# A change to a kernel

A Trainium2 kernel in raw Bass. Each change is traced through the code before it is run; then its result is given, and at the end why.

## The inputs

From the reference program:

~~~python
D_MODEL = 2048
BATCH = 1
SEQ = 256
DEPTH = 1
D_MIX = D_MODEL
D_LRU = D_MIX // 2
D_RET = D_MIX - D_LRU
LRU_BLOCKS = 8
LRU_BLOCK_W = D_LRU // LRU_BLOCKS
CONV_W = 4
LRU_C = 8.0
RET_HEADS = 8
RET_HD = D_RET // RET_HEADS
CHUNK = 128
ROPE_BASE = 10000.0
D_FF = ((8 * D_MODEL + 3 * 256 - 1) // (3 * 256)) * 256
EPS = 1e-6
SPLITS = (D_LRU, 2 * D_LRU, 2 * D_LRU + D_RET, 2 * D_LRU + 2 * D_RET, 2 * D_LRU + 3 * D_RET)
D_IN = 2 * D_LRU + 4 * D_RET
GRID_W = 64
CTX_LEN = 256
D_SGU = D_MODEL // 4
SGU_HEADS = 4
SGU_HD = D_SGU // SGU_HEADS
SGU_CHUNK = 128
D_MLSTM = D_MODEL // 2
MLSTM_HEADS = 4
MLSTM_HD = D_MLSTM // MLSTM_HEADS
MLSTM_CHUNK = 128
QK_CONV = 3
D_POOL = D_MODEL // 4
POOL_WINDOWS = (2, 4, 8, 16)
POOL_GC = D_POOL // len(POOL_WINDOWS)
N_GATES = 2 * 2 * MLSTM_HEADS
OFF_U = 0
OFF_V = OFF_U + D_SGU
OFF_P = OFF_V + D_SGU
OFF_Q = OFF_P + D_POOL
OFF_O = OFF_Q + D_MLSTM
OFF_K = OFF_O + D_MLSTM
OFF_VM = OFF_K + D_MLSTM
OFF_G = OFF_VM + D_MLSTM
def setup_inputs(seed=0):
    out = dict(first_inputs(seed))
    for name, value in second_inputs(seed + 1).items():
        if name != "x":
            out[name + "_2"] = value
    return out
def setup_inputs(seed=0):
    import zlib
    import numpy as np
    out = dict(_drawn_inputs(seed))
    spreads = {}
    factors = {'ln1_w': 2.794,
     'conv_b': 3.105,
     'gate_a_b': 64.0,
     'gate_x_b': 55.733,
     'ret_gn_w': 6.287,
     'ln2_w': 3.99,
     'final_norm_w': 2.784,
     'ctx_2': 4.078,
     'c_ctx_2': 4.571,
     'ada_b_2': 2.953,
     'norm_mix_2': 4.089,
     'norm_ffn_2': 18.908,
     'sgu_norm_2': 8.0,
     'sgu_b_2': 4.675,
     'mlstm_norm_2': 42.419,
     'pool_scale_2': 3.384,
     'qk_conv_2': 3.285}
    for name, (base, spread) in spreads.items():
        noise = np.random.default_rng([zlib.crc32(name.encode()), seed]).standard_normal(out[name].shape)
        drawn = base * np.exp(spread * noise) if base else spread * noise
        out[name] = __import__('jax').numpy.asarray(drawn.astype(out[name].dtype))
    for name, factor in factors.items():
        out[name] = (out[name] * factor).astype(out[name].dtype)
    return out
~~~

## The kernel

This version passes the check below. Parts that the changes do not touch are left out, as marked.

~~~python
from contextlib import ExitStack
import numpy as np
import concourse.bass as bass
from concourse import mybir
ALU = mybir.AluOpType
ACT = mybir.ActivationFunctionType
AX = mybir.AxisListType
F32 = mybir.dt.float32
F32R = mybir.dt.float32r
U32 = mybir.dt.uint32
I32 = mybir.dt.int32
P = 128
NB = 2
T = NB * P
D = 2048
KT = D // P
EPS = 1e-6
CW = 512
CK = 4
CPT = KT // CK
SLOTS_W = 4
LEAD = 2
D_LRU = 1024
LB = D_LRU // P
CONV_W = 4
LRU_C = 8.0
HEADS = 8
W_IN_TILES = 6144 // CW
D_FF = 5632
FT = D_FF // CW
C_Q, C_V, C_G = 2048, 4096, 5120
D_SGU = 512
SH = 4
PW = (2, 4, 8, 16)
GRID_W = 64
MH = 4
MD = 256
MKT = MD // P
D_ML = MH * MD
MB = D_ML // P
O_U, O_V, O_P, O_Q, O_O, O_K, O_VM, O_G = 0, 512, 1024, 1536, 2560, 3584, 4608, 5632
W2_TILES = O_G // CW
CTX_TILES = 2 * D_ML // CW
NG = 16
VA = MD + 1
NKEY = 128
PH = 8
TOPK = 16
SLOTS = PH * TOPK
GATH = 8
GSTEP = 2 * GATH
LOWEST = -3.0e38
ADA_TILES = 6 * D // CW
ADA_STEP = 2
OUT_TILES = D // CW
FF_FIRST = "gggg" + "uauauaua" + "aaaa"
FF_STEP = "gggg" + "uauauaua" + "dadadaad"
FF_LAST = "aad" * 4
S_IN = 0
S_OUT = S_IN + W_IN_TILES * CPT
S_FFN = S_OUT + OUT_TILES * CPT
S_STEP = S_FFN + len(FF_FIRST)
S_LAST = S_STEP + (FT - 1) * len(FF_STEP)
S_CTX = S_LAST + len(FF_LAST)
S_IN2 = S_CTX + CTX_TILES * CPT
S_OUT2 = S_IN2 + W2_TILES * CPT
S_WQ = S_OUT2 + OUT_TILES * CPT
NCH = S_WQ + OUT_TILES * CPT
Q_IN = 0
Q_OUT = Q_IN + W_IN_TILES
Q_FFN = Q_OUT + OUT_TILES
Q_CTX = Q_FFN + 2 * FT
Q_IN2 = Q_CTX + CTX_TILES
Q_OUT2 = Q_IN2 + W2_TILES
Q_WQ = Q_OUT2 + OUT_TILES
COL, NCOL = {}, 0
# ... lines 77 to 84 left out
def lin(const, i=None, step=0):
    return const if i is None else i * step + const
def build(nc, a, out, until=99):
    with ExitStack() as ctx:
        sems = {}
        def sem(name):
            if name not in sems:
                sems[name] = ctx.enter_context(nc.semaphore(name))
            return sems[name]
        class Chain:
            def __init__(self, eng, name):
                self.eng, self.sem, self.n = eng, sem(name), 0
            def mark(self, ins):
                self.n += 1
                ins.then_inc(self.sem, 1)
            def sync(self):
                self.eng.wait_ge(self.sem, self.n)
            def __call__(self, ins):
                self.mark(ins)
                self.sync()
# ... lines 105 to 110 left out
        arena = ctx.enter_context(nc.sbuf_tensor("arena", [P, words], F32))
        arena_at = nc.lookup_mloc(arena).addr
        def view(name, where, off, shape, dt=F32):
            return nc.alloc_sbuf_tensor_at(name, [P] + shape, dt, offset=arena_at + 4 * (region[where] + off))
# ... lines 115 to 117 left out
        X = view("X", "X", 0, [NB, D])
        UH = view("UH", "UH", 0, [KT, T], F32R)
        UL = view("UL", "UL", 0, [KT, T], F32R)
        raw = view("raw", "RAW", 0, [SLOTS_W, CK * CW])
        WH = view("WH", "WH", 0, [SLOTS_W, CK * CW], F32R)
        WL = view("WL", "RAW", 0, [SLOTS_W, CK * CW], F32R)
        bank = [ctx.enter_context(nc.psum_tensor(f"bank{i}", [P, CW], F32)) for i in range(8)]
        ACC = [bank[0:2], bank[2:4]]
        DB = bank[4:8]
        ALLB = DB + bank[0:4]
        small_at = [0]
        def tiny(name, shape, dt=F32):
            n = int(np.prod(shape))
            v = view(name, "small", small_at[0], shape, dt)
            small_at[0] += -(-n // 8) * 8
            assert small_at[0] <= 512
            return v
        def col(name, j=0, n=1, rows=P):
            o, w = COL[name]
            assert j + n <= w
            return cols[0:rows, o + j:o + j + n]
# ... lines 139 to 153 left out
        XN = view("XN", "TMP", 0, [NB, D])
# ... lines 155 to 169 left out
        FH = view("FH", "P", 0, [CK, T], F32R)
        FL = view("FL", "P", 1024, [CK, T], F32R)
# ... lines 172 to 176 left out
        def half(j):
            return lambda b: Pin[:, b // 4, 1024 * j + (b % 4) * T:1024 * j + (b % 4 + 1) * T]
        def wide(j):
            return Pin[:, :, 1024 * j:1024 * (j + 1)]
# ... lines 181 to 195 left out
        P2 = view("P2", "P", 0, [NB, O_G])
        XN2 = view("XN2", "P", 0, [NB, D])
        l_pad = view("l_pad", "TMP", 4112, [MB, T + 2])
        l_v1 = view("l_v1", "TMP", 4112, [NB, MH, VA])
# ... lines 200 to 211 left out
        q_tok = view("q_tok", "P", 8192, [NB, D])
        q_t = view("q_t", "P", 4096, [2 * PH, T])
        key_s = view("key_s", "P", 8192, [NB, 2 * PH, NKEY])
        cand = view("cand", "TMP", 0, [PH, TOPK, TOPK])
        hot = view("hot", "TMP", 4096, [PH, TOPK, TOPK])
        top_v = view("top_v", "MISC", 0, [2 * PH, TOPK])
        top_i = view("top_i", "MISC", 256, [2 * PH, TOPK], U32)
        top_f = view("top_f", "MISC", 512, [2 * PH, TOPK])
        best_v = view("best_v", "MISC", 768, [PH, TOPK])
        best_i = view("best_i", "MISC", 896, [PH, TOPK], U32)
        pick_i = view("pick_i", "P", 4096, [SLOTS], U32)
        pick_f = view("pick_f", "P", 4096 + SLOTS, [SLOTS])
        exp_f = [view(f"exp_f{i}", "P", 4096 + SLOTS * (2 + i), [SLOTS]) for i in range(2)]
        soft = view("soft", "P", 4096 + SLOTS * 4, [PH])
        idx = view("idx", "P", 4096 + SLOTS * 5, [NB, SLOTS], U32)
        gate_w = view("gate_w", "P", 4096 + SLOTS * 7, [NB, SLOTS])
        dots = view("dots", "P", 4096 + SLOTS * 9, [NB, SLOTS])
        step_dots = view("step_dots", "P", 4096 + SLOTS * 11, [GSTEP])
        step_idx = view("step_idx", "P", 4096 + SLOTS * 12, [2, GATH], U32)
        v_sum = view("v_sum", "P", 8192, [2, D])
        nfin = view("nfin", "TMP", 0, [D])
        rows_g = view("rows_g", "RAW", 0, [GATH, D])
        gtok = tiny("gtok", [NB, NG])
        m_st = tiny("m_st", [2, 2 * NB + 1])
# ... lines 236 to 240 left out
        def lat_half(o):
            return lambda b: P2[:, b // 4, o + (b % 4) * T:o + (b % 4 + 1) * T]
# ... lines 243 to 265 left out
        def span(n):
            return slice(n * P, (n + 1) * P)
        def scan_ap(x, d, n):
            r = x[:, d, n * P:(n + 1) * P]
            return r if d == 0 else r[:, ::-1]
        def last_of(x, d, n):
            t = (n + 1) * P - 1 if d == 0 else n * P
            return x[:, d, t:t + 1]
        def hdim(x):
            return x[:, :].unsqueeze(2)
        block = ctx.enter_context(nc.Block())
        @block.sync
        def _(sp):
            sp.dma_start(cols[:, 0:NCOL], a["cols"]).then_inc(sem("cols_landed"), 16)
            sp.dma_start(ident[:, :], a["ident"]).then_inc(sem("ident_landed"), 16)
            def load_chunk(c, s):
                sp.dma_start(raw[:, s, :], a["wstream"][c]).then_inc(raw_landed[s], 16)
            for s in range(SLOTS_W):
                load_chunk(s, s)
            loads = [S_OUT, S_OUT, S_FFN, S_CTX, S_IN2, S_IN2, S_OUT2, S_OUT2, NCH, NCH]
            with sp.Fori(1, min(loads[min(until, 9)] + SLOTS_W, NCH) // SLOTS_W) as i:
                for s in range(SLOTS_W):
                    sp.wait_ge(split_used, lin(s + 1 - SLOTS_W, i, SLOTS_W))
# ... lines 289 to 298 left out
        def _(pool):
# ... lines 300 to 320 left out
            if until < 9:
                return
            for table, g0, b in (("u_tab", 0, 0), ("u_tab", SLOTS, 1), ("v_tab", 2 * SLOTS, 0), ("v_tab", 3 * SLOTS, 1)):
                if g0 < 2 * SLOTS:
                    pool.wait_ge(sem("idx_ready"), b + 1)
                with pool.Fori(0, SLOTS // GSTEP) as i:
                    for s in range(GSTEP):
                        if s % GATH == 0:
                            pool.tensor_copy(step_idx[:, s // GATH, :], idx[:, b, bass.ds(lin(s, i, GSTEP), GATH)]).then_inc(
                                sem("step_idx_ready"), 1)
                            pool.wait_ge(sem("step_idx_ready"), lin(g0 // GATH + s // GATH + 1, i, GSTEP // GATH))
                        pool.wait_ge(sem("row_used"), lin(g0 + s + 1, i, GSTEP))
                        pool.sem_inc(sem("gathers"), 1)
                        pool.indirect_dma_start(
                            out=rows_g[:, s % GATH, :], out_offset=None, in_=a[table],
                            in_offset=bass.IndirectOffsetOnAxis(ap=step_idx[:, s // GATH, s % GATH:s % GATH + 1], axis=0),
                        ).then_inc(sem(f"row_landed{s % GATH}"), 16)
        @block.tensor
        def _(pe):
# ... lines 340 to 353 left out
            def tile(n, q, par, i=None, per=0, qper=0):
                pe.wait_ge(acc_free_act, lin(q + 1, i, qper))
                pe.wait_ge(acc_free_dve, lin(q + 1, i, qper))
                for m in range(CPT):
                    products(n + m, ACC[par], m * CK, CK, i, per, UH, UL, first=m == 0, last=m == CPT - 1)
            def linear(n0, q0, tiles):
                with pe.Fori(0, tiles // 2) as i:
                    for par in range(2):
                        tile(n0 + CPT * par, q0 + par, (q0 + par) % 2, i, 2 * CPT, 2)
                if tiles % 2:
                    tile(n0 + CPT * (tiles - 1), q0 + tiles - 1, (q0 + tiles - 1) % 2)
            def turn(src, banks, name, wait=None, per_bank=4):
                for j, bk in enumerate(banks):
                    if wait:
                        wait(j)
                    for m in range(per_bank):
                        mm = pe.transpose(bk[:, m * P:(m + 1) * P], src(j, m), ident[:, :])
                    mm.then_inc(sem(name), 1)
            def norm_turned(rows, call, xn):
                pe.wait_ge(sem("xn_ready"), NB * (rows + 1))
                turn(lambda j, m: xn[:, m % 2, (2 * j + m // 2) * P:(2 * j + m // 2 + 1) * P], ALLB, "xn_turned")
            def u_ready(call):
                pe.wait_ge(sem("u_ready"), KT * (call + 1))
# ... lines 377 to 464 left out
            def turn_ff(i=None, nth=0):
                pe.wait_ge(sem("ff_ready"), lin(nth + 1, i, 1))
                for j in range(2):
                    for m in range(4):
                        k = 2 * j + m // 2
                        mm = pe.transpose(bank[2 + j][:, m * P:(m + 1) * P], ff[:, m % 2, k * P:(k + 1) * P], ident[:, :])
                mm.then_inc(sem("ff_turned"), 1)
            def ada_turned(i=None, nth=0):
                for t in range(ADA_STEP):
                    pe.wait_ge(sem("ada_rows_ready"), lin(ADA_STEP * nth + t + 1, i, ADA_STEP))
                    for j in range(CW // P):
                        mm = pe.matmul(ACC[0][t][:, 2 * j:2 * j + 2], ada_rows[0:4, t, j * P:(j + 1) * P],
                                       col("sel", 0, 2, rows=4), start=True, stop=True)
                    mm.then_inc(sem("ada_cols"), 1)
# ... lines 479 to 481 left out
            ada_turned()
            with pe.Fori(0, FT - 1) as i:
                step(FF_STEP, S_STEP, i, tile=1)
                ada_turned(i, 1)
# ... lines 486 to 490 left out
            def gates(s):
                g = DB[2]
                for b in range(NB):
                    for k in range(KT):
                        for part in (UH, UL):
                            mm = pe.matmul(g[:, b * NG:(b + 1) * NG], part[:, k, span(b)].bitcast(F32), wg[:, k, :],
                                           start=part is UH and k == 0, stop=part is UL and k == KT - 1)
                mm.then_inc(sem("gate_ps"), 1)
            def gate_rows(s):
                pe.wait_ge(sem("gtok_ready"), s + 1)
                for typ in range(2):
                    for d in range(2):
                        for b in range(NB):
                            mm = pe.matmul(DB[2 + typ][0:MH, d * T + b * P:d * T + (b + 1) * P],
                                           gtok[:, b, (2 * d + typ) * MH:(2 * d + typ + 1) * MH], ident[:, :], start=True,
                                           stop=True)
                mm.then_inc(sem("gate_rows_ps"), 1)
            def keys_turned(S):
                turn(lambda j, m: S.k_raw(m % 2, 2 * j + m // 2), bank[0:4], "k_turned")
                pe.wait_ge(sem("k_silu"), S.s + 1)
                for j in range(4):
                    for m in range(4):
                        mm = pe.transpose(bank[j][:, m * P:(m + 1) * P], S.kT(4 * (j % 2) + m)[:, span(j // 2)], ident[:, :])
                    mm.then_inc(sem("k_back"), 1)
# ... lines 515 to 530 left out
            def update(S, n):
                for h in range(MH):
                    pe.wait_ge(sem("vw_ready"), upd[0] * MH + h + 1)
                    for kt in range(MKT):
                        mm = pe.matmul(ALLB[2 * h + kt][:, 0:VA], S.k_tok(n, h * MD + kt * P, P), vw[:, h % 2, :], start=True,
                                       stop=True)
                    mm.then_inc(sem("state_ps"), 1)
                upd[0] += 1
                pe.wait_ge(sem("state_ready"), upd[0])
# ... lines 540 to 556 left out
            if until < 6:
                return
            norm_turned(4, 3, XN2)
            u_ready(3)
            linear(S_IN2, Q_IN2, W2_TILES)
# ... lines 562 to 584 left out
            L = streams[1]
# ... lines 586 to 604 left out
                def weights(h):
                    pe.matmul(DB[h % 2][:, 0:P], ident[0:MH, h:h + 1].to_broadcast([MH, P]), L.b[:, d, span(n)], start=True,
                              stop=False)
                    pe.matmul(DB[h % 2][:, 0:P], ident[:, :], mask[:, d, :], start=False, stop=True).then_inc(
                        sem("arg_ps"), 1)
# ... lines 610 to 632 left out
            def spread(column):
                for j in range(4):
                    for m in range(4):
                        mm = pe.matmul(DB[j][:, m * P:(m + 1) * P], column(4 * j + m).to_broadcast([P, P]), ident[:, :],
                                       start=True, stop=True)
                    mm.then_inc(sem("spread_ps"), 1)
# ... lines 639 to 643 left out
            pe.wait_ge(sem("spread_ready"), 8)
            norm_turned(5, 4, XN2)
            u_ready(4)
            spread(lambda k: sc_ffn[:, k:k + 1])
# ... lines 648 to 656 left out
            for b in range(NB):
                for hp in range(2 * PH):
                    mm = pe.matmul(ALLB[4 * b + hp // 4][:, (hp % 4) * NKEY:(hp % 4 + 1) * NKEY], q_t[:, hp, span(b)],
                                   keys[:, hp % 2, :], start=True, stop=True)
                    if hp % 4 == 3:
                        mm.then_inc(sem("key_ps"), 1)
        @block.scalar
        def _(act):
            chain = Chain(act, "act_chain")
            def hi(n, i=None, per=0):
                if i is None and n >= NCH:
                    return
                act.wait_ge(raw_landed[n % SLOTS_W], lin(16 * (n // SLOTS_W + 1), i, 16 * per // SLOTS_W))
                act.activation(WH[:, n % SLOTS_W, :], raw[:, n % SLOTS_W, :], ACT.Copy).then_inc(hi_ready, 1)
            def tile(n, evacuate, i=None, per=0):
                for m in range(CPT):
                    hi(n + LEAD + m, i, per)
                act.wait_ge(split_used, lin(n + CPT, i, per))
                evacuate()
            def linear(n0, q0, tiles, evacuate):
                pairs = tiles // 2
                last = n0 + tiles * CPT == NCH
                with act.Fori(0, pairs - last) as i:
                    for par in range(2):
                        tile(n0 + CPT * par, lambda: evacuate((q0 + par) % 2, lin(par, i, 2)), i, 2 * CPT)
                for t in range(2 * (pairs - last), tiles):
                    tile(n0 + CPT * t, lambda: evacuate((q0 + t) % 2, t))
            def to(dst, width):
                def evacuate(par, t):
                    act.activation(dst(t), ACC[par][0][:, 0:width], ACT.Copy).then_inc(acc_free_act, 1)
                return evacuate
            def nothing(par, t):
                act.sem_inc(acc_free_act, 1)
            def root(call):
                act.wait_ge(sem("ms_ready"), call + 1)
                act.activation(rms[:, :], ms[:, :], ACT.Sqrt).then_inc(sem("rms_ready"), 1)
            def norm_turned(rows, call, scale, bias=None):
                root(rows)
                for j in range(8):
                    act.wait_ge(sem("xn_turned"), 8 * call + j + 1)
                    for m in range(2):
                        k = 2 * j + m
                        src = ALLB[j][:, m * T:(m + 1) * T]
                        if bias is None:
                            ins = act.activation(UH[:, k, :], src, ACT.Copy, scale=scale(k))
                        else:
                            ins = act.activation(UH[:, k, :], src, ACT.Identity, scale=scale(k), bias=bias(k))
                        ins.then_inc(sem("uh_ready"), 1)
# ... lines 705 to 713 left out
            norm_turned(0, 0, lambda k: col("ln1", k))
            linear(S_IN, Q_IN, W_IN_TILES, to(lambda t: Pin[:, 0, bass.ds(t * CW, CW)], CW))
            if until < 2:
                return
# ... lines 718 to 785 left out
            def turned(i=None, nth=0):
                act.wait_ge(sem("ff_turned"), lin(nth + 1, i, 1))
                for k in range(CK):
                    act.activation(FH[:, k, :], bank[2 + k // 2][:, (k % 2) * T:(k % 2 + 1) * T], ACT.Copy).then_inc(
                        sem("ffh_ready"), 1)
            step(FF_FIRST, S_FFN)
            turned()
            with act.Fori(0, FT - 1) as i:
                step(FF_STEP, S_STEP, i, tile=1)
                turned(i, 1)
# ... lines 796 to 799 left out
            def pads(name, base, banks, pad, done):
                for j in range(4):
                    act.wait_ge(sem(name), base + j + 1)
                    act.activation(pad[:, 2 * j:2 * j + 2, 1:T + 1], banks[j][:, :].rearrange("p (b t) -> p b t", t=T),
                                   ACT.Copy).then_inc(sem(done), 1)
# ... lines 805 to 835 left out
            norm_turned(3, 2, lambda k: sc_mix[:, 1, k:k + 1], lambda k: modt[:, k, 1:2])
            linear(S_CTX, Q_CTX, CTX_TILES, to(lambda t: kv[:, 0, bass.ds(t * CW, CW)], CW))
            if until < 5:
                return
# ... lines 840 to 843 left out
            norm_turned(4, 3, lambda k: sc_mix[:, 0, k:k + 1], lambda k: modt[:, k, 0:1])
            linear(S_IN2, Q_IN2, W2_TILES, to(lambda t: P2[:, 0, bass.ds(t * CW, CW)], CW))
            if until < 7:
                return
# ... lines 848 to 863 left out
            L = streams[1]
# ... lines 865 to 876 left out
                def weights(h):
                    act.wait_ge(sem("arg_ps"), x + h + 1)
                    if x + h >= 2:
                        act.wait_ge(sem("num_ps"), x + h - 1)
                    act.activation(wb[:, h % 2, :], DB[h % 2][:, 0:P], ACT.Exp, bias=co[:, 0, d, n, h:h + 1]).then_inc(
                        sem("w_exp"), 1)
# ... lines 883 to 903 left out
            def spread(q, dst):
                for j in range(4):
                    act.wait_ge(sem("spread_ps"), 4 * q + j + 1)
                    act.activation(dst[:, j * CW:(j + 1) * CW], DB[j][:, :], ACT.Copy).then_inc(sem("spread_ready"), 1)
# ... lines 908 to 913 left out
            spread(3, sh_row)
            linear(S_WQ, Q_WQ, OUT_TILES, to(lambda t: q_tok[:, 0, bass.ds(t * CW, CW)], CW))
            act.wait_ge(sem("hf_ready"), NB)
            for j in range(8):
# ... lines 918 to 920 left out
            for j in range(8):
                act.wait_ge(sem("key_ps"), j + 1)
                act.activation(key_s[:, j // 4, 4 * (j % 4):4 * (j % 4) + 4, :],
                               ALLB[j][:, :].rearrange("p (b t) -> p b t", t=NKEY), ACT.Copy).then_inc(sem("key_s_ready"), 1)
            if until < 9:
                return
# ... lines 927 to 929 left out
            act.wait_ge(sem("dots_done"), 1)
            act.activation(dots[:, :, :], dots[:, :, :], ACT.Gelu_apprx_tanh).then_inc(sem("dots_gelu"), 1)
            act.dma_start(nfin[:, :], a["nfin"].partition_broadcast(P)).then_inc(sem("nfin_landed"), 16)
            for b in range(NB):
# ... lines 934 to 936 left out
        def _(dve):
            link = Chain(dve, "dve_chain")
            def lo(n, i=None, per=0):
                if i is None and n >= NCH:
                    return
                dve.wait_ge(hi_ready, lin(n + 1, i, per))
                dve.tensor_tensor(WL[:, n % SLOTS_W, :], raw[:, n % SLOTS_W, :], WH[:, n % SLOTS_W, :].bitcast(F32),
                                  ALU.subtract).then_inc(lo_ready, 1)
            def tile(n, evacuate, i=None, per=0):
                for m in range(CPT):
                    lo(n + LEAD + m, i, per)
                dve.wait_ge(split_used, lin(n + CPT, i, per))
                evacuate()
            def linear(n0, q0, tiles, evacuate):
                pairs = tiles // 2
                last = n0 + tiles * CPT == NCH
                with dve.Fori(0, pairs - last) as i:
                    for par in range(2):
                        tile(n0 + CPT * par, lambda: evacuate((q0 + par) % 2, lin(par, i, 2)), i, 2 * CPT)
                for t in range(2 * (pairs - last), tiles):
                    tile(n0 + CPT * t, lambda: evacuate((q0 + t) % 2, t))
            def to(dst, width):
                def evacuate(par, t):
                    dve.tensor_copy(dst(t), ACC[par][1][:, 0:width]).then_inc(acc_free_dve, 1)
                return evacuate
            def add_to_x(par, t):
                for b in range(NB):
                    x = X[:, b, bass.ds(t * CW, CW)]
                    ins = dve.tensor_tensor(x, ACC[par][b][:, :], x, ALU.add)
                ins.then_inc(acc_free_dve, 1)
            def norm_rows(call, x, xn):
                for b in range(NB):
                    link(dve.tensor_tensor_reduce(xn[:, b, :], x[:, b, :], x[:, b, :], 1.0, 0.0, ALU.mult, ALU.add,
                                                  ss[:, b:b + 1]))
                dve.tensor_scalar(ms[:, :], ss[:, :], 1.0 / D, EPS, ALU.mult, ALU.add).then_inc(sem("ms_ready"), 1)
                dve.wait_ge(sem("rms_ready"), call + 1)
                link(dve.reciprocal(rinv[:, :], rms[:, :]))
                for b in range(NB):
                    dve.tensor_scalar(xn[:, b, :], x[:, b, :], rinv[:, b:b + 1], None, ALU.mult).then_inc(
                        sem("xn_ready"), 1)
            def norm_turned(rows, call, x, xn, scale, bias=None):
                norm_rows(rows, x, xn)
                for k in range(KT):
                    src = ALLB[k // 2][:, (k % 2) * T:(k % 2 + 1) * T]
                    dve.wait_ge(sem("uh_ready"), KT * call + k // 2 * 2 + 2)
                    if bias is None:
                        ins = dve.scalar_tensor_tensor(UL[:, k, :], src, scale(k), UH[:, k, :].bitcast(F32), ALU.mult,
                                                       ALU.subtract)
                    else:
                        link(dve.tensor_scalar(mod_tmp[:, k % 2, :], src, scale(k), bias(k), ALU.mult, ALU.add))
                        ins = dve.tensor_tensor(UL[:, k, :], mod_tmp[:, k % 2, :], UH[:, k, :].bitcast(F32), ALU.subtract)
                    ins.then_inc(sem("u_ready"), 1)
# ... lines 989 to 1011 left out
            norm_turned(0, 0, X, XN, lambda k: col("ln1", k))
            linear(S_IN, Q_IN, W_IN_TILES, to(lambda t: Pin[:, 1, bass.ds(t * CW, CW)], CW))
            if until < 2:
                return
# ... lines 1016 to 1113 left out
            def up(i=None, nth=0):
                dve.wait_ge(acc_free_act, lin(Q_FFN + 2 + 2 * (nth + 1), i, 2))
                if i is not None:
                    dve.wait_ge(sem("ff_turned"), lin(nth, i, 1))
                for b in range(NB):
                    ins = dve.tensor_tensor(ff[:, b, :], ACC[1][b][:, :], ff_g[:, b, :], ALU.mult)
                ins.then_inc(sem("ff_ready"), 1)
                dve.sem_inc(acc_free_dve, 2)
            def turned(i=None, nth=0):
                for k in range(CK):
                    dve.wait_ge(sem("ffh_ready"), lin(CK * nth + k // 2 * 2 + 2, i, CK))
                    dve.tensor_tensor(FL[:, k, :], bank[2 + k // 2][:, (k % 2) * T:(k % 2 + 1) * T],
                                      FH[:, k, :].bitcast(F32), ALU.subtract).then_inc(sem("ffT_ready"), 1)
            def add_down(n, j, i=None, per=0):
                dve.wait_ge(split_used, lin(n + 1, i, per))
                for b in range(NB):
                    x = X[:, b, j * CW:(j + 1) * CW]
                    ins = dve.tensor_tensor(x, DB[2 * (j % 2) + b][:, :], x, ALU.add)
                ins.then_inc(sem("down_added"), 1)
            def step(kinds, n, i=None, tile=0):
                m = dict.fromkeys(kinds, 0)
                for p, kind in enumerate(kinds):
                    lo(n + LEAD + p, i, len(FF_STEP))
                    m[kind] += 1
                    if kind == "u" and m[kind] == CPT:
                        dve.wait_ge(split_used, lin(n + p + 1, i, len(FF_STEP)))
                        up(i, tile)
                    if kind == "d":
                        add_down(n + p, m[kind] - 1, i, len(FF_STEP))
            def modulation(i=None, nth=0):
                for t in range(ADA_STEP):
                    dve.wait_ge(sem("ada_cols"), lin(ADA_STEP * nth + t + 1, i, ADA_STEP))
                    w = CW // P
                    m = modt[:, bass.ds(lin(w * (ADA_STEP * nth + t), i, w * ADA_STEP), w), :]
                    dve.tensor_tensor(m, ACC[0][t][:, 0:2 * w].rearrange("p (j r) -> p j r", r=2), m, ALU.add).then_inc(
                        sem("mod_ready"), 1)
            step(FF_FIRST, S_FFN)
            turned()
            modulation()
            with dve.Fori(0, FT - 1) as i:
                step(FF_STEP, S_STEP, i, tile=1)
                modulation(i, 1)
# ... lines 1156 to 1174 left out
            def conv(S, dst, taps, padded, base):
                for j in range(4):
                    dve.wait_ge(sem(padded), base + (4 if S.lat else j + 1))
                    for tap in range(3):
                        for b in (2 * j, 2 * j + 1):
                            w, x = col("qkconv", tap * 2 * MB + taps + b), S.pad[:, b, tap:tap + T]
                            if tap == 0:
                                link.mark(dve.tensor_scalar(dst(b), x, w, None, ALU.mult))
                            else:
                                link.mark(dve.scalar_tensor_tensor(dst(b), x, w, dst(b), ALU.mult, ALU.add))
                        link.sync()
            def edges(S):
                for t in (0, T + 1):
                    link.mark(dve.memset(S.pad[:, :, t:t + 1], 0.0))
                link.sync()
            def gates(s):
                dve.wait_ge(sem("gate_ps"), s + 1)
                dve.tensor_copy(gtok[:, :, :], DB[2][:, 0:NB * NG].rearrange("p (b g) -> p b g", g=NG)).then_inc(
                    sem("gtok_ready"), 1)
# ... lines 1194 to 1225 left out
            def columns(S):
                dve.wait_ge(sem("cols_ps"), S.s + 1)
                for k in range(5) if S.lat else (1, 4):
                    w = 2 * NB * MH
                    link.mark(dve.tensor_copy(co[:, k, :, :, :].rearrange("p d n h -> p (d n h)"), DB[2][:, k * w:(k + 1) * w]))
                link.sync()
                dve.sem_inc(sem("co_ready"), 1)
            def ones(S):
                link.mark(dve.memset(S.v1[:, :, :, MD:VA], 1.0))
                for n in range(NB):
                    link.mark(dve.tensor_copy(S.v1[:, n, :, 0:MD], S.v(n).rearrange("p (h e) -> p h e", e=MD)))
                link.sync()
# ... lines 1238 to 1255 left out
            norm_turned(3, 2, ctx_x, ctx_n, lambda k: sc_mix[:, 1, k:k + 1], lambda k: modt[:, k, 1:2])
            linear(S_CTX, Q_CTX, CTX_TILES, to(lambda t: kv[:, 1, bass.ds(t * CW, CW)], CW))
            if until < 5:
                return
            C = streams[0]
# ... lines 1261 to 1275 left out
            if until < 6:
                return
            norm_turned(4, 3, X, XN2, lambda k: sc_mix[:, 0, k:k + 1], lambda k: modt[:, k, 0:1])
            linear(S_IN2, Q_IN2, W2_TILES, to(lambda t: P2[:, 1, bass.ds(t * CW, CW)], CW))
            gates(1)
            if until < 7:
# ... lines 1282 to 1308 left out
            L = streams[1]
            dve.wait_ge(sem("pool_y_ps"), len(PW))
            edges(L)
            qT = lat_half(O_Q)
            conv(L, qT, 0, "q_pad_ready", 0)
            dve.sem_inc(sem("q_conv"), 1)
            conv(L, L.kT, MB, "k_pad_ready", 4)
            dve.sem_inc(sem("k_conv"), 1)
            dve.wait_ge(acc_free_act, Q_OUT2 + 2)
            dve.wait_ge(acc_free_dve, Q_OUT2 + 2)
            ones(L)
            dve.sem_inc(sem("v1_ready"), 1)
            gate_rows(L)
            dve.wait_ge(sem("ml_scores"), 1)
            for j in range(2):
                link.mark(dve.tensor_copy(sc_t[:, 2 * j:2 * j + 2, :, :].rearrange("p h n t -> p (h n t)"), DB[j][:, :]))
            link.sync()
            dve.sem_inc(sem("sc_t_ready"), 1)
            columns(L)
            x = 0
            for step, d, n in L.steps:
                def weights(h):
                    dve.wait_ge(sem("w_exp"), x + h + 1)
                    dve.tensor_tensor(wb[:, h % 2, :], wb[:, h % 2, :], sc_t[:, h, n, :], ALU.mult).then_inc(sem("w_ready"), 1)
                weights(0)
                for h in range(MH):
                    if h + 1 < MH:
                        weights(h + 1)
                    dve.wait_ge(sem("inter_ready"), x + h + 1)
                    t = ml_t[:, h % 2, :]
                    link(dve.tensor_tensor(t, t, ACC[h % 2][0][:, 0:VA], ALU.add))
                    link(dve.scalar_tensor_tensor(den[:, 0:1], t[:, MD:VA], -1.0, t[:, MD:VA], ALU.mult, ALU.max))
                    link(dve.tensor_scalar(den[:, 0:1], den[:, 0:1], co[:, 3, d, n, h:h + 1], None, ALU.max))
                    link(dve.reciprocal(den[:, 1:2], den[:, 0:1]))
                    y = P2[:, n, O_K + h * MD:O_K + (h + 1) * MD]
                    if step == 0:
                        ins = dve.tensor_scalar(y, t[:, 0:MD], den[:, 1:2], None, ALU.mult)
                    else:
                        ins = dve.scalar_tensor_tensor(y, t[:, 0:MD], den[:, 1:2], y, ALU.mult, ALU.add)
                    ins.then_inc(sem("h_ready"), 1)
                x += MH
                dve.wait_ge(sem("h_ready"), x)
                if step == 0:
                    update(L, d, n)
            nh = [P, MH, MD]
            for n in range(NB):
                y = P2[:, n, O_K:O_K + D_ML]
                sq = P2[:, n, O_Q:O_Q + D_ML]
                link(dve.tensor_tensor(sq, y, y, ALU.mult))
                link(dve.tensor_reduce(l_ms[2][:, n * MH:(n + 1) * MH], sq.rearrange("p (h e) -> p h e", e=MD), AX.X, ALU.add))
            dve.tensor_scalar(l_ms[0][:, :], l_ms[2][:, :], 1.0 / MD, EPS, ALU.mult, ALU.add).then_inc(sem("ml_ms"), 1)
            dve.wait_ge(sem("ml_root"), 1)
            link(dve.reciprocal(l_ms[2][:, :], l_ms[1][:, :]))
            dve.wait_ge(sem("ml_gate"), 1)
            for n in range(NB):
                y = P2[:, n, O_K:O_K + D_ML]
                yh = y.rearrange("p (h e) -> p h e", e=MD)
                link(dve.tensor_tensor(yh, yh, l_ms[2][:, n * MH:(n + 1) * MH].unsqueeze(2).to_broadcast(nh), ALU.mult))
                link(dve.tensor_tensor(y, y, P2[:, n, O_O:O_O + D_ML], ALU.mult))
            dve.sem_inc(sem("ml_y_ready"), 1)
            for b in range(MB):
                dve.wait_ge(sem("yh2_ready"), 8 + b // 2 * 2 + 2)
                dve.scalar_tensor_tensor(UL[:, 4 + b, :], DB[b // 2][:, (b % 2) * T:(b % 2 + 1) * T], col("mlnorm", b),
                                         UH[:, 4 + b, :].bitcast(F32), ALU.mult, ALU.subtract).then_inc(sem("y2_ready"), 1)
            if until < 8:
                return
            def add_gated(par, t):
                for b in range(NB):
                    ins = dve.tensor_tensor(g_tmp[:, b, :], ACC[par][b][:, :], gb1[:, bass.ds(t * CW, CW)], ALU.mult)
                ins.then_inc(sem("gated"), 1)
                dve.wait_ge(sem("gated"), t + 1)
                for b in range(NB):
                    x = X[:, b, bass.ds(t * CW, CW)]
                    ins = dve.tensor_tensor(x, g_tmp[:, b, :], x, ALU.add)
                ins.then_inc(acc_free_dve, 1)
            dve.wait_ge(sem("spread_ready"), 8)
            linear(S_OUT2, Q_OUT2, OUT_TILES, add_gated)
            dve.wait_ge(acc_free_dve, Q_WQ + 2)
            norm_turned(5, 4, X, XN2, lambda k: sc_ffn[:, k:k + 1], lambda k: modt[:, 3 * KT + k, 0:1])
            linear(S_WQ, Q_WQ, OUT_TILES, to(lambda t: q_tok[:, 1, bass.ds(t * CW, CW)], CW))
            dve.wait_ge(sem("spread_ready"), 16)
            for b in range(NB):
                link(dve.tensor_tensor(XN2[:, b, :], XN2[:, b, :], sc_row[:, :], ALU.mult))
                link(dve.tensor_tensor(XN2[:, b, :], XN2[:, b, :], sh_row[:, :], ALU.add))
                dve.sem_inc(sem("hf_ready"), 1)
            if until < 9:
                return
            def top16(values, keep, pos):
                for r in range(2):
                    w = slice(8 * r, 8 * r + 8)
                    for v, k in zip(values, keep):
                        link.mark(dve.max(k[:, w], v))
                    link.sync()
                    for v, k, p in zip(values, keep, pos):
                        link.mark(dve.max_index(p[:, w], k[:, w], v))
                        if r == 0:
                            link.mark(dve.match_replace(v, k[:, w], v, LOWEST))
                    link.sync()
            def choose(b):
                dve.wait_ge(sem("key_s_ready"), 8)
                top16([key_s[:, b, hp, :] for hp in range(2 * PH)], [top_v[:, hp, :] for hp in range(2 * PH)],
                      [top_i[:, hp, :] for hp in range(2 * PH)])
                link.mark(dve.tensor_copy(top_f[:, :, :], top_i[:, :, :]))
                both = top_v[:, :, :].rearrange("p (h s) k -> p h s k", s=2)
                full = [P, PH, TOPK, TOPK]
                link(dve.tensor_tensor(cand[:, :, :, :], both[:, :, 0, :].unsqueeze(3).to_broadcast(full),
                                       both[:, :, 1, :].unsqueeze(2).to_broadcast(full), ALU.add))
                top16([cand[:, h, :, :].rearrange("p a b -> p (a b)") for h in range(PH)], [best_v[:, h, :] for h in range(PH)],
                      [best_i[:, h, :] for h in range(PH)])
                ranks = best_i[:, :, :].rearrange("p h k -> p (h k)")
                of = top_f[:, :, :].rearrange("p (h s) k -> p h s k", s=2)
                hots = hot[:, :, :, :].rearrange("p h j k -> p (h j) k")
                o = COL["iota"][0]
                for s in range(2):
                    op, by = (ALU.logical_shift_right, 4) if s == 0 else (ALU.bitwise_and, TOPK - 1)
                    link(dve.tensor_scalar(pick_i[:, :], ranks, by, None, op))
                    link(dve.tensor_copy(pick_f[:, :], pick_i[:, :]))
                    link(dve.tensor_tensor(hots, cols[:, o:o + TOPK].unsqueeze(1).to_broadcast([P, SLOTS, TOPK]),
                                           pick_f[:, :].unsqueeze(2).to_broadcast([P, SLOTS, TOPK]), ALU.is_equal))
                    link(dve.tensor_tensor(hot[:, :, :, :], hot[:, :, :, :], of[:, :, s, :].unsqueeze(2).to_broadcast(full),
                                           ALU.mult))
                    link(dve.tensor_reduce(exp_f[s][:, :], hots, AX.X, ALU.add))
                link(dve.scalar_tensor_tensor(pick_f[:, :], exp_f[0][:, :], float(NKEY), exp_f[1][:, :], ALU.mult, ALU.add))
                dve.tensor_copy(idx[:, b, :], pick_f[:, :]).then_inc(sem("idx_ready"), 1)
                w = gate_w[:, b, :].rearrange("p (h k) -> p h k", k=TOPK)
                dve.tensor_tensor(w, best_v[:, :, :], best_v[:, :, 0:1].to_broadcast([P, PH, TOPK]), ALU.subtract).then_inc(
                    sem("best_ready"), 1)
                dve.wait_ge(sem("soft_exp"), b + 1)
                link(dve.tensor_reduce(soft[:, :], w, AX.X, ALU.add))
                link(dve.reciprocal(soft[:, :], soft[:, :]))
                link(dve.tensor_tensor(w, w, soft[:, :].unsqueeze(2).to_broadcast([P, PH, TOPK]), ALU.mult))
            def landed(g0, s, i):
                dve.wait_ge(sem(f"row_landed{s % GATH}"), lin(16 * ((g0 + s) // GATH + 1), i, 16 * GSTEP // GATH))
            dve.sem_inc(sem("row_used"), GATH)
            for b in range(NB):
                choose(b)
            for b in range(NB):
                g0 = b * SLOTS
                with dve.Fori(0, SLOTS // GSTEP) as i:
                    for s in range(GSTEP):
                        landed(g0, s, i)
                        r = rows_g[:, s % GATH, :]
                        dve.tensor_tensor_reduce(r, r, XN2[:, b, :], 1.0, 0.0, ALU.mult, ALU.add,
                                                 step_dots[:, s:s + 1]).then_inc(sem("row_used"), 1)
                    dve.wait_ge(sem("row_used"), lin(GATH + g0 + GSTEP, i, GSTEP))
                    dve.tensor_copy(dots[:, b, bass.ds(i * GSTEP, GSTEP)], step_dots[:, :]).then_inc(sem("dots_kept"), 1)
                    dve.wait_ge(sem("dots_kept"), lin(b * SLOTS // GSTEP + 1, i, 1))
            dve.wait_ge(sem("dots_kept"), NB * SLOTS // GSTEP)
            dve.sem_inc(sem("dots_done"), 1)
            dve.wait_ge(sem("dots_gelu"), 1)
            link(dve.tensor_tensor(gate_w[:, :, :], gate_w[:, :, :], dots[:, :, :], ALU.mult))
            for b in range(NB):
                g0 = (NB + b) * SLOTS
                link(dve.memset(v_sum[:, :, :], 0.0))
                with dve.Fori(0, SLOTS // GSTEP) as i:
                    for s in range(GSTEP):
                        landed(g0, s, i)
                        dve.wait_ge(sem("row_used"), lin(GATH + g0 + s - 1, i, GSTEP))
                        v = v_sum[:, s % 2, :]
                        dve.scalar_tensor_tensor(v, rows_g[:, s % GATH, :], gate_w[:, b, bass.ds(lin(s, i, GSTEP), 1)], v,
                                                 ALU.mult, ALU.add).then_inc(sem("row_used"), 1)
                dve.wait_ge(sem("row_used"), GATH + g0 + SLOTS)
                v = v_sum[:, 0, :]
                link(dve.tensor_tensor(v, v, v_sum[:, 1, :], ALU.add))
                link(dve.tensor_tensor(v, v, gb2[:, :], ALU.mult))
                x = X[:, b, :]
                link(dve.tensor_tensor(x, x, v, ALU.add))
                link(dve.tensor_tensor_reduce(v_sum[:, 1, :], x, x, 1.0, 0.0, ALU.mult, ALU.add, ss[:, b:b + 1]))
                dve.tensor_scalar(ms[:, b:b + 1], ss[:, b:b + 1], 1.0 / D, EPS, ALU.mult, ALU.add).then_inc(sem("fin_ms"), 1)
                dve.wait_ge(sem("fin_root"), b + 1)
                link(dve.reciprocal(rinv[:, b:b + 1], rms[:, b:b + 1]))
                dve.wait_ge(sem("nfin_landed"), 16)
                dve.scalar_tensor_tensor(x, x, rinv[:, b:b + 1], nfin[:, :], ALU.mult, ALU.mult).then_inc(
                    sem("out_ready"), 1)
def tables():
    f = np.float32
    pos, half = np.arange(T, dtype=f), P // 2
    freq = (f(10000.0) ** (-np.arange(0, P, 2, dtype=f) / f(P))).astype(f)
    ang = pos[:, None] * freq[None, :]
    rope = np.stack([np.cos(ang), np.sin(ang)], 1).astype(f).reshape(NB, P, 2, half).transpose(1, 0, 2, 3)
    lg = np.log1p(-np.exp2(-5.0 - np.arange(HEADS, dtype=np.float64)))
    k = np.arange(P)
    diff = k[None, :] - k[:, None]
    decay = np.where(diff[:, None, :] >= 0, np.exp(lg[None, :, None] * np.maximum(diff, 0)[:, None, :]), 0.0) * P ** -0.5
    xi = np.exp(lg[None, :] * (k[:, None] + 1))
    zeta = np.exp(lg[None, :] * (P - 1 - k[:, None])) * P ** -0.5
    rows = T // GRID_W
    pool = np.zeros((P, len(PW), NB, T))
    for g, w in enumerate(PW):
        def box(n):
            i = np.arange(n)
            lo, hi = np.clip(i - w // 2, 0, n), np.clip(i - w // 2 + w, 0, n)
            return ((i[None, :] >= lo[:, None]) & (i[None, :] < hi[:, None])).astype(np.float64)
        m = np.kron(box(rows), box(GRID_W))
        m = m / m.sum(1, keepdims=True) - np.eye(T)
        pool[:, g] = m.T.reshape(NB, P, T).transpose(1, 0, 2)
    mask = np.stack([np.where(diff >= 0, 0.0, -1e30), np.where(diff <= 0, 0.0, -1e30)], 1)
    sel = np.zeros((P, 2))
    sel[[0, 2], 0] = sel[[1, 3], 1] = 1.0
    out = {"rope": rope, "decay": decay, "pool_t": pool, "mask": mask, "ident": np.eye(P), "xi": xi, "zeta": zeta, "sel": sel,
           "iota": np.tile(np.arange(TOPK), (P, 1))}
    return {n: np.ascontiguousarray(v, dtype=f) for n, v in out.items()}
def chunks(w, rows_first=False):
    k, n = w.shape
    c = w.reshape(k // (CK * P), CK, P, n // CW, CW)
    c = c.transpose(0, 3, 2, 1, 4) if rows_first else c.transpose(3, 0, 2, 1, 4)
    return c.reshape(c.shape[0], c.shape[1], P, CK * CW)
def layout(v):
    t = tables()
    one = {n: np.asarray(x) for n, x in v.items()}
    first = {n: x[0] for n, x in one.items() if n not in ("x", "final_norm_w", "c_ctx_2", "ctx_2", "c_2", "norm_final_2")}
    stream = np.empty((NCH, P, CK * CW), np.float32)
    def put(at, c):
        c = c.reshape(-1, P, CK * CW)
        stream[at:at + len(c)] = c
    w2 = first["w_in_2"]
    put(S_IN, chunks(first["w_in"]))
    put(S_OUT, chunks(first["w_out"]))
    gate, up, down = chunks(first["w_ffn_gate"]), chunks(first["w_ffn_up"]), chunks(first["w_ffn_down"], True)
    ada = chunks(first["ada_w_2"])
    at = S_FFN
    for i in range(FT + 1):
        rest = {"g": list(gate[i]), "u": list(up[i])} if i < FT else {}
        rest["a"] = list(ada[ADA_STEP * i:ADA_STEP * (i + 1)].reshape(-1, P, CK * CW))
        rest["d"] = list(down[i - 1]) if i else []
        for kind in FF_FIRST if i == 0 else FF_STEP if i < FT else FF_LAST:
            stream[at] = rest[kind].pop(0)
            at += 1
    put(S_CTX, chunks(w2[:, O_K:O_G]))
    put(S_IN2, chunks(w2[:, :O_G]))
    put(S_OUT2, chunks(first["w_out_2"]))
    put(S_WQ, chunks(first["peer_wq_2"]))
    def down_cols(x):
        return np.ascontiguousarray(x.reshape(-1, P).T)
    parts = {"ln1": down_cols(first["ln1_w"]), "ln2": down_cols(first["ln2_w"]), "ba": down_cols(first["gate_a_b"]),
             "bx": down_cols(first["gate_x_b"]), "conv": down_cols(first["conv_w"]), "convb": down_cols(first["conv_b"]),
             "lam": down_cols(first["lru_lambda"]), "gnw": down_cols(first["ret_gn_w"]), "nmix": down_cols(first["norm_mix_2"]),
             "nffn": down_cols(first["norm_ffn_2"]), "ada_b": down_cols(first["ada_b_2"]),
# ... lines 1547 to 1555 left out
    def c(x):
        return np.ascontiguousarray(x)
# ... lines 1558 to 1567 left out
def kernel(**inputs):
    import concourse.bacc as bacc
    from concourse.bass_utils import run_bass_kernel_spmd
    nc = bacc.Bacc("TRN2", target_bir_lowering=False, num_devices=1)
    arrays = {f"in_{n}_dram": np.ascontiguousarray(x) for n, x in layout(inputs).items()}
    args = {n[3:-5]: nc.dram_tensor(n, x.shape, mybir.dt.from_np(x.dtype), kind="ExternalInput").ap()
            for n, x in arrays.items()}
    out = nc.dram_tensor("out_dram", (1, T, D), F32, kind="ExternalOutput").ap()
    build(nc, args, out)
    return run_bass_kernel_spmd(nc, [arrays], core_ids=[0]).results[0]["out_dram"]
~~~

## The check

Each version is built for the chip and then run in the instruction-level simulator with its race detector on. The run must end, and the outputs must be finite and agree with the reference within bounds. A version can fail by a data race, a semaphore race, a deadlock, NaN or inf, wrong values, a read of memory that it has not written, or a refusal by the build. The simulator fills memory that was never written with NaN and refuses most reads of bytes that still belong to an earlier tile.

## Change 1, to the kernel above

~~~diff
--- before.py
+++ after.py
@@ -1399,21 +1399,25 @@
                     for v, k in zip(values, keep):
                         link.mark(dve.max(k[:, w], v))
                     link.sync()
+                    yield
                     for v, k, p in zip(values, keep, pos):
                         link.mark(dve.max_index(p[:, w], k[:, w], v))
-                        if r == 0:
+                    if r == 0:
+                        yield
+                        for v, k in zip(values, keep):
                             link.mark(dve.match_replace(v, k[:, w], v, LOWEST))
                     link.sync()
+                    yield
             def choose(b):
-                dve.wait_ge(sem("key_s_ready"), 8)
-                top16([key_s[:, b, hp, :] for hp in range(2 * PH)], [top_v[:, hp, :] for hp in range(2 * PH)],
+                dve.wait_ge(sem("key_s_ready"), 4 * (b + 1))
+                yield from top16([key_s[:, b, hp, :] for hp in range(2 * PH)], [top_v[:, hp, :] for hp in range(2 * PH)],
                       [top_i[:, hp, :] for hp in range(2 * PH)])
                 link.mark(dve.tensor_copy(top_f[:, :, :], top_i[:, :, :]))
                 both = top_v[:, :, :].rearrange("p (h s) k -> p h s k", s=2)
                 full = [P, PH, TOPK, TOPK]
                 link(dve.tensor_tensor(cand[:, :, :, :], both[:, :, 0, :].unsqueeze(3).to_broadcast(full),
                                        both[:, :, 1, :].unsqueeze(2).to_broadcast(full), ALU.add))
-                top16([cand[:, h, :, :].rearrange("p a b -> p (a b)") for h in range(PH)], [best_v[:, h, :] for h in range(PH)],
+                yield from top16([cand[:, h, :, :].rearrange("p a b -> p (a b)") for h in range(PH)], [best_v[:, h, :] for h in range(PH)],
                       [best_i[:, h, :] for h in range(PH)])
                 ranks = best_i[:, :, :].rearrange("p h k -> p (h k)")
                 of = top_f[:, :, :].rearrange("p (h s) k -> p h s k", s=2)
@@ -1428,6 +1432,7 @@
                     link(dve.tensor_tensor(hot[:, :, :, :], hot[:, :, :, :], of[:, :, s, :].unsqueeze(2).to_broadcast(full),
                                            ALU.mult))
                     link(dve.tensor_reduce(exp_f[s][:, :], hots, AX.X, ALU.add))
+                    yield
                 link(dve.scalar_tensor_tensor(pick_f[:, :], exp_f[0][:, :], float(NKEY), exp_f[1][:, :], ALU.mult, ALU.add))
                 dve.tensor_copy(idx[:, b, :], pick_f[:, :]).then_inc(sem("idx_ready"), 1)
                 w = gate_w[:, b, :].rearrange("p (h k) -> p h k", k=TOPK)
@@ -1437,23 +1442,31 @@
                 link(dve.tensor_reduce(soft[:, :], w, AX.X, ALU.add))
                 link(dve.reciprocal(soft[:, :], soft[:, :]))
                 link(dve.tensor_tensor(w, w, soft[:, :].unsqueeze(2).to_broadcast([P, PH, TOPK]), ALU.mult))
-            def landed(g0, s, i):
+            def landed(g0, s, i=None):
                 dve.wait_ge(sem(f"row_landed{s % GATH}"), lin(16 * ((g0 + s) // GATH + 1), i, 16 * GSTEP // GATH))
             dve.sem_inc(sem("row_used"), GATH)
-            for b in range(NB):
-                choose(b)
-            for b in range(NB):
-                g0 = b * SLOTS
-                with dve.Fori(0, SLOTS // GSTEP) as i:
-                    for s in range(GSTEP):
-                        landed(g0, s, i)
-                        r = rows_g[:, s % GATH, :]
-                        dve.tensor_tensor_reduce(r, r, XN2[:, b, :], 1.0, 0.0, ALU.mult, ALU.add,
-                                                 step_dots[:, s:s + 1]).then_inc(sem("row_used"), 1)
-                    dve.wait_ge(sem("row_used"), lin(GATH + g0 + GSTEP, i, GSTEP))
-                    dve.tensor_copy(dots[:, b, bass.ds(i * GSTEP, GSTEP)], step_dots[:, :]).then_inc(sem("dots_kept"), 1)
-                    dve.wait_ge(sem("dots_kept"), lin(b * SLOTS // GSTEP + 1, i, 1))
-            dve.wait_ge(sem("dots_kept"), NB * SLOTS // GSTEP)
+            for _ in choose(0):
+                pass
+            pieces = choose(1)
+            for s in range(SLOTS):
+                landed(0, s)
+                r = rows_g[:, s % GATH, :]
+                dve.tensor_tensor_reduce(r, r, XN2[:, 0, :], 1.0, 0.0, ALU.mult, ALU.add, dots[:, 0, s:s + 1]).then_inc(
+                    sem("row_used"), 1)
+                if s % GATH == GATH - 1:
+                    next(pieces, None)
+            for _ in pieces:
+                pass
+            with dve.Fori(0, SLOTS // GSTEP) as i:
+                for s in range(GSTEP):
+                    landed(SLOTS, s, i)
+                    r = rows_g[:, s % GATH, :]
+                    dve.tensor_tensor_reduce(r, r, XN2[:, 1, :], 1.0, 0.0, ALU.mult, ALU.add,
+                                             step_dots[:, s:s + 1]).then_inc(sem("row_used"), 1)
+                dve.wait_ge(sem("row_used"), lin(GATH + SLOTS + GSTEP, i, GSTEP))
+                dve.tensor_copy(dots[:, 1, bass.ds(i * GSTEP, GSTEP)], step_dots[:, :]).then_inc(sem("dots_kept"), 1)
+                dve.wait_ge(sem("dots_kept"), lin(1, i, 1))
+            dve.wait_ge(sem("dots_kept"), SLOTS // GSTEP)
             dve.sem_inc(sem("dots_done"), 1)
             dve.wait_ge(sem("dots_gelu"), 1)
             link(dve.tensor_tensor(gate_w[:, :, :], gate_w[:, :, :], dots[:, :, :], ALU.mult))
~~~

### Trace

1. The hunks in order.
 - `top16`: becomes a generator. The `match_replace` calls move out of the `max_index` loop, with yields added. Touches key_s or cand, top_v/top_i or best_v/best_i, and dve_chain.
 - `choose`: waits `key_s_ready` for 4*(b+1) instead of 8, and both `top16` calls become `yield from`.
 - Pick loop: one yield per s, after the `exp_f[s]` reduce.
 - `landed`: `i` gets a default of None.
 - Main part: choose(0) runs whole. The row loop of b=0 is unrolled over 128 rows with pieces of choose(1) between them and writes dots[:, 0, s] directly. The b=1 loop stays a Fori. The dots_kept target falls from 16 to 8.

2. `top16`, r=0. `max_index(p, k, v)` reads v for all lists, then a yield, then `match_replace(v, ...)` overwrites v. The first `link.sync()` has already made k complete. No wait stands between the index reads of v and the replaces that write the same v, and none stood there in the kernel before the change, which passes. The r=1 `max` reads v only after `link.sync()`, whose count includes the replaces. Each p goes to its own slice of 8, so no index is overwritten. The r=1 reads of v are closed by that sync.

3. Does a yield between a mark and a sync spoil the chain count? `Chain.n` advances at build time in emission order. The instructions placed at the yields increment row_used and never dve_chain, and the b=0 loop is unrolled, so no chain instruction is repeated by a Fori. The counts stay exact.

4. Number of pieces. `top16` yields 3 times for r=0 and 2 for r=1, so 5 per call and 10 for two, plus 2 in the pick loop: 12. The row loop calls `next` 16 times, the 13th call runs the tail, and later calls return None. `for _ in pieces` then does nothing. No part of choose(1) is lost.

5. Row semaphores in the unrolled loop. s=0 waits row_landed0 for 16*(0//8+1)=16; s=8 waits 32; s=64 waits 144; s=127 waits row_landed7 for 256. Pool gather g needs row_used at g+1, with 8 given at the start. Gather 8 needs 9, which is the completion of row 0. For b=1, s=0, i=0 the wait is 16*(128//8+1)=272, and each trip adds 32. At i=7, s=15 it reaches 16*(143//8+1)+224=512, which is 32 fills of slot 7. Consistent.

6. Is there a deadlock? Pool needs idx_ready at 2 before the second table pass. choose(1) increments it at the 13th `next`, after s=103, and waits there only for soft_exp at 2. Neither needs a gather beyond 127. The ACT lines that raise soft_exp are left out, but best_ready still reaches 1 and then 2 in the same order. No printed cycle appears.

7. dots[:, 0, s] is written without dots_kept. In the first trip of the b=1 Fori, `row_used` is waited for 8+128+16=152. That total needs all 128 completions of b=0 as well as 16 of b=1. dots_kept then goes 1 to 8 and the final wait is 8, equal to 128//16. Only after it does `dots_done` rise for ACT. Ordered.

8. Shared buffers of choose(0) and choose(1). choose(1) starts after choose(0) has ended with synced links and a soft_exp wait. Its writes go to idx[:, 1], while Pool reads idx[:, 0] into step_idx: words 4096+640+128 onward against 4096+640 onward, disjoint. XN2 lies at P 0 to 4095, and the row loop reads it with no overlap with the picks at P 4096 and up. rows_g starts at RAW and runs on into WH, and cand/hot are in TMP. No clash here.

9. The lowered wait. choose(0) now waits `key_s_ready` for 4. ACT raises it once per j after `key_ps` j+1, and j=0..3 fill key_s[:, 0]. The data that choose(0) reads is therefore complete. What else did 8 order? ACT's j=7 wait needs key_ps 8, so 8 also meant that every key matmul of PE had finished. Value 4 means only that the b=0 matmuls had.

10. What do the b=1 matmuls read? Their operand is `q_t[:, hp, span(b)]`, with q_t at P 4096 and shape [16, 256], words 4096 to 8191. For hp=0, b=1 that is words 4096+128 to 4096+255, i.e. 4224 to 4351. For hp=1, b=1 it is 4480 to 4607.

11. What does choose(0) write there? `pick_i` covers 4096 to 4223, q_t hp=0 of b=0, already used. `pick_f` is at 4096+128, words 4224 to 4351: exactly the hp=0, b=1 operand. `exp_f[1]` at 4480 to 4607 is exactly hp=1, b=1. idx[:, 0] at 4736 to 4863 is hp=2, b=1. gate_w[:, 0] at 4992 to 5119 is hp=3, b=1.

12. Does any later wait in choose(0) close it? Between the `key_s_ready` wait and `link(dve.tensor_copy(pick_f[:, :], pick_i[:, :]))` stand only dve_chain syncs, which PE never increments. The soft_exp wait comes after pick_f, exp_f, idx and gate_w have been written. DVE knows PE only through the fourth key_ps. The Trainium skill's overview states that the engines run in parallel and are ordered only through semaphores, so the PE read of b=1 and the DVE write of pick_f are unordered.

13. Does the long DVE work before the write help? About 48 list operations per r=0 round delay pick_f well past the likely end of PE's 16 matmuls. That is time and no order, so values would probably stay right while a detector based on ordering reports the pair. The build-time facts do not change with it.

14. Remaining places: `landed` with i=None gives a plain number through `lin`; the new operand dots[:, 0, s:s+1] is a one-element F32 SBUF output like step_dots. Both are legal.

15. Weighing: the pieces, chain counts, row semaphores and dots ordering hold. The one fault is the pair in steps 10 to 12, present on every schedule as a missing order. The forecast is a data race on the words shared by q_t and pick_f, with later overlaps at exp_f, idx and gate_w; wrong values are much less likely because of the delay.

Verdict before the run: it fails with a data race (chance of passing: 8 in 100).

### Result

The version failed with a data race.

~~~text
RaceCondition: Single-core race (core 0)
WRITE(pick_f_148) without proper synchronization with prior op READ(q_t_138) which is PE instruction #8721, but this WRITE is only synchronized with PE instructions through #8720.
Prior Instruction I-4287 :  PE Matmult out=[dt.float32@bank0_set:[[512, 128], [1, 128]]] in=[dt.float32@keys_105_set:[[256, 128], [1, 128]], dt.float32@q_t_138_set+128:[[4096, 128], [1, 128]]] start_tensor_calc=True stop_tensor_calc=True tile_size=(128, 128) tile_position=(0, 0) 
[cut]
~~~

## Trying a fix

Steps 10 to 12 found this fault. PE #8721 reads `q_t` at +128, the hp=0, b=1 operand on the words of `pick_f`; the known #8720 closes the four key_ps groups of b=0. The repair tried here orders all b=1 reads before `pick_f`, `exp_f`, `idx` and `gate_w`.

~~~diff
--- before.py
+++ after.py
@@ -1420,4 +1420,5 @@
                 yield from top16([cand[:, h, :, :].rearrange("p a b -> p (a b)") for h in range(PH)], [best_v[:, h, :] for h in range(PH)],
                       [best_i[:, h, :] for h in range(PH)])
+                dve.wait_ge(sem("key_s_ready"), 8)
                 ranks = best_i[:, :, :].rearrange("p h k -> p (h k)")
                 of = top_f[:, :, :].rearrange("p (h s) k -> p h s k", s=2)
~~~

The eighth `key_s_ready` follows ACT's wait for the eighth `key_ps`, so every `q_t` read precedes the picks. Pool's `step_idx` and DVE's `dots` writes come later still. The early `top16` rounds write outside P or in `key_s[:, 0]`, and keep their wait for 4. PE and ACT need nothing from `choose` to reach 8, so no cycle or count changes. The main risk is a later overlap in the interleaved rows that the first race hid. Chance of passing: 89 in 100.

The patched version passed the check.

The run confirms that the added wait cures the fault: the early `top16` rounds on half the scores stay, and the picks wait for the last key matmul, so just that overlap with the b=1 matmuls is given up. In `choose(1)` the wait repeats a count already met. The interleaved rows brought no second fault; the patched version was not run on a chip. No other printed place needs the same mending.

## Why change 1 failed

The deciding rule, that engines are ordered only by semaphores, comes from the Trainium skill's overview. Before the change, the wait for 8 at the top of `choose` protected these lines: it also ordered PE's last reads of `q_t` before every pick write. A chip lacks the order too: an early write would corrupt `key_s[:, 1]`. The long DVE work before it makes a hit unlikely (not run).

The trace in hindsight. The forecast was right, and steps 9 to 12 found the reported pair; step 12 decided it. Step 13 says "About 48 list operations per r=0 round": 48 holds for the first `top16` call (16 lists, three operations each), while the `cand` call has 24. The verdict does not rest on it. These counts hold when recomputed: 12 yields, the tail after s=103, and waits of 272, 512 and 152.

Step 6 rested on left-out ACT lines for `soft_exp`, and step 8 on left-out region sizes. The pass of the patched version settles both for the simulator, and bears out steps 2 to 7 there on the yields, chain counts and row semaphores. Wrong values on a chip remain untested.

To carry over. When a wait is lowered so that work starts on half the data, list what the old count also ordered: here the other engine's remaining reads of an operand whose words, under another view name, the early work overwrites.
